# A change to a kernel

A Trainium2 kernel in Tile. Each change is traced through the code before it is run; then its result is given, and at the end why.

## The inputs

From the reference program:

~~~python
D_MODEL = 2048
BATCH = 1
SEQ = 256
DEPTH = 1
N_MEM = 256
D_MIX = 2 * D_MODEL
D_SSD = D_MIX // 2
D_SC = D_MIX - D_SSD
SSD_HEADDIM = 64
SSD_HEADS = D_SSD // SSD_HEADDIM
SSD_GROUPS = 4
SSD_STATE = 128
SSD_CONV = 4
SSD_CHUNK = 256
D_XBC = D_SSD + 2 * SSD_GROUPS * SSD_STATE
DT_MIN = 1e-3
DT_MAX = 1e-1
SC_CONV = 3
SC_GROUPS = 16
XA_HEADS = 4
XA_HEADDIM = 128
D_XA = XA_HEADS * XA_HEADDIM
D_FF = ((8 * D_MODEL + 3 * 256 - 1) // (3 * 256)) * 256
NORM_EPS = 1e-5
D_IN_PROJ = D_SSD + D_XBC + SSD_HEADS + 3 * D_SC
IN_SPLITS = [D_SSD,
             D_SSD + D_XBC,
             D_SSD + D_XBC + SSD_HEADS,
             D_SSD + D_XBC + SSD_HEADS + D_SC,
             D_SSD + D_XBC + SSD_HEADS + 2 * D_SC]
kernel_name = "hybrid_ssd_shortconv_memxattn_trunk"
~~~

The reference program's inputs, by name, type and shape:

~~~text
x: float32 [1, 256, 2048]
mem: float32 [1, 256, 2048]
norm_mix: float32 [1, 2048]
w_in: float32 [1, 2048, 11296]
ssd_conv_w: float32 [1, 4, 3072]
ssd_conv_b: float32 [1, 3072]
dt_bias: float32 [1, 32]
a_log: float32 [1, 32]
d_skip: float32 [1, 32]
ssd_norm: float32 [1, 2048]
sc_conv_w: float32 [1, 3, 2048]
sc_norm: float32 [1, 2048]
w_out: float32 [1, 4096, 2048]
mem_norm: float32 [2048]
norm_xa: float32 [1, 2048]
w_q: float32 [1, 2048, 512]
w_k: float32 [1, 2048, 512]
w_v: float32 [1, 2048, 512]
w_o: float32 [1, 512, 2048]
norm_ffn: float32 [1, 2048]
w_gate: float32 [1, 2048, 5632]
w_up: float32 [1, 2048, 5632]
w_down: float32 [1, 5632, 2048]
norm_final: float32 [2048]
~~~

## The kernel

This version passes the check below. Parts that the changes do not touch are left out, as marked.

~~~python
import concourse.bass as bass
import concourse.tile as tile
from concourse import mybir
F32 = mybir.dt.float32
F32R = mybir.dt.float32r
AF = mybir.ActivationFunctionType
ALU = mybir.AluOpType
PSUM = bass.MemoryType.PSUM
DRAM = bass.MemoryType.DRAM
T = 256
D = 2048
KT = D // 128
FF = 5632
FT = FF // 128
FN = FF // 512
SEVEN = {n: 3 if n < 10 else 2 for n in range(1, 11)}
IN_SEVEN = (4, 8, 10, 12, 14, 16, 18, 20)
OUT_GAPS = (2, 5, 4, 5)
GAPS = {0: (2, 4, 5, 4, 5, 4), 2: (2, 3, 2, 3, 2, 3, 2, 3)}
H = 32
EPS = 1e-5
NEG = -3.0e38
XSCALE = 128.0 ** -0.5
_W = [("nmix", 16), ("nmem", 16), ("nxa", 16), ("nffn", 16),
      ("nssd", 16), ("nsc", 16), ("cw", 96), ("cb", 24), ("sw", 48),
      ("dsk", 16), ("dtb", 32), ("alog", 32)]
VOFF, _o = {}, 0
for _n, _k in _W:
    VOFF[_n] = _o
    _o += _k
NV = _o
ZT, XT, BT, CT = 0, 16, 32, 36
SCOL = {"scu": 5152, "scb": 7200, "scc": 9248}
def mixer_groups():
    o = []
    for g in range(4):
        o += [("B", BT + g, g), ("C", CT + g, g)]
        z = [("z", ZT + t, t) for t in range(4 * g, 4 * g + 4)]
        x = [("xs", XT + t, t) for t in range(4 * g, 4 * g + 4)]
        o += z[0:2] + x[0:2] + z[2:4] + x[2:4]
    ssd = [o[i:i + 4] for i in range(0, 40, 4)]
    sc = [(k, n) for n in range(4) for k in ("scc", "scu", "scb")]
    return sc[0:2] + ssd[0:2] + [a for p in zip(sc[2:10], ssd[2:10]) for a in p] + sc[10:]
def out_order():
    late = (6, 7, 14, 15)
    return ([(n, c) for n in range(2) for c in range(KT) if c not in late] + [(n, c) for n in range(2) for c in late])
def in_units():
    o = []
    for n in range(2, 22, 2):
        g, u = [[("in", n + i, c) for c in range(KT // 2)] for i in range(2)]
        if n in IN_SEVEN:
            o.append([(g[0], u[0])])
            k = g[1:] + u[1:]
        else:
            k = g + u
        o += [[(a,) for a in k[i:i + 2]] for i in range(0, len(k), 2)]
    return o
def ffn_units():
    o = [[((m, 0, c),)] for h in range(2) for m in "gu" for c in range(4 * h, 4 * h + 4)]
    for n in range(1, FN):
        if n in SEVEN:
            plan = {2: ("g2 g3 g4 u2 u3 u4", "g5 g6 g7 u5 u6 u7"),
                    3: ("g3 g4 u3", "g5 u4 g6", "g7 u5 u6 u7")}[SEVEN[n]]
            for q, rest in enumerate(plan):
                o.append([(("g", n, q), ("u", n, q))])
                k = [(a[0], n, int(a[1])) for a in rest.split()]
                o += [[(a,) for a in k[i:i + 2]] for i in range(0, len(k), 2)]
        else:
            o += [[((m, n, c),), ((m, n, c + 1),)] for m in "gu" for c in range(0, KT // 2, 2)]
    return o
def down_units():
    o = []
    for n in (0, 2):
        q = len(GAPS[n])
        plain = [("d", n + i, c) for i in range(2) for c in range(q, FT // 2)]
        tail = 2 if n == 0 else 4
        for c, k in enumerate(GAPS[n]):
            o += [[(a,) for a in plain[i:min(i + 2, k)]] for i in range(0, k, 2)]
            del plain[:k]
            o.append([(("d", n, c), ("d", n + 1, c))])
        o += [[(a,) for a in plain[i:min(i + 2, len(plain) - tail)]] for i in range(0, len(plain) - tail, 2)]
        o.append([(a,) for a in plain[-tail:]])
    return o
def out_units():
    o, q = [], len(OUT_GAPS)
    plain = [("wo", n, c) for n in (2, 3) for c in range(q, KT)]
    for c, k in enumerate(OUT_GAPS):
        o += [[(a,) for a in plain[i:min(i + 2, k)]] for i in range(0, k, 2)]
        del plain[:k]
        o.append([(("wo", 2, c), ("wo", 3, c))])
    return o + [[(a,) for a in plain[i:i + 2]] for i in range(0, len(plain), 2)]
def order_of(units):
    return [k for u in units for part in u for k in part]
def stream_plan():
    p = [(("a0",), 512), (("b0",), 512)]
    p += [(("ab", kt), 1024) for kt in range(1, KT)]
    p += [(k, 1024) for k in order_of(in_units())]
    p += [(("wo", n, c), 1024) for n, c in out_order()]
    p += [(k, 1024) for k in order_of(out_units())]
    p += [((m, c), 1024) for m in "kqv" for c in range(KT // 2)]
    p += [(("o", n, c), 1024) for n in range(4) for c in range(2)]
    p += [(k, 1024) for k in order_of(ffn_units() + down_units())]
    return p
def trunk(tc, wst, vecs, xp, xtp, mp, mtp, wdt_in, nfin, outp):
# ... lines 105 to 108 left out
    for _, w in plan:
        offs.append(o)
        o += 128 * w
    from contextlib import ExitStack
    with ExitStack() as ctx:
        E = ctx.enter_context
        cp = E(tc.tile_pool(name="const", bufs=1))
        rawp = E(tc.tile_pool(name="raw", bufs=6))
        hip = E(tc.tile_pool(name="hi", bufs=4))
        lop = E(tc.tile_pool(name="lo", bufs=4))
        sp = E(tc.tile_pool(name="slots", bufs=63))
        tp = E(tc.tile_pool(name="tmp", bufs=8))
        gtp = E(tc.tile_pool(name="gate", bufs=4))
        bp = E(tc.tile_pool(name="blocks", bufs=2))
        fp = E(tc.tile_pool(name="feat", bufs=3))
        accp = E(tc.tile_pool(name="acc", bufs=4, space=PSUM))
        mscp = E(tc.tile_pool(name="msc", bufs=4, space=PSUM))
        drp = E(tc.tile_pool(name="scr", bufs=1, space=DRAM))
        E(tc.manual_schedule(engines={mybir.EngineType.PE, mybir.EngineType.SP}))
        cnt = [0]
        def nm(s):
            cnt[0] += 1
            return f"{s}{cnt[0]}"
        def slot(shape=(128, 512), dt=F32):
            return sp.tile(list(shape), dt, tag="s", name=nm("s"))
        def tmp(shape=(128, T)):
            return tp.tile(list(shape), F32, tag="t", name=nm("t"))
        def acc():
            return accp.tile([128, 512], F32, tag="a", name=nm("a"))
        def msc():
            return mscp.tile([128, 512], F32, tag="m", name=nm("m"))
        mm = nc.tensor.matmul
        act = nc.scalar.activation
        tt = nc.vector.tensor_tensor
        ts = nc.vector.tensor_scalar
        stt = nc.vector.scalar_tensor_tensor
        gtt = nc.gpsimd.tensor_tensor
        raws, his, los = {}, {}, {}
        nload, nsplit = [0], [0]
        before = {}
        def load_to(n):
            while nload[0] < min(n, len(plan)):
                i = nload[0]
                w = plan[i][1]
                for f in before.pop(i, ()):
                    f()
                r = rawp.tile([128, 1024], F32, tag="r", name=nm("r"))
                nc.sync.dma_start(r[:, :w], wst[offs[i]:offs[i] + 128 * w].rearrange("(p n) -> p n", p=128))
                raws[i] = r
                nload[0] += 1
        held, pair_parts = {}, {}
# ... lines 160 to 162 left out
        def pair_sums(key, u):
            g = held.pop(key)
            a, b = slice(0, 512), slice(512, 1024)
            f = bp.tile([128, 1024], F32, tag="b", name=nm("b"))
# ... lines 167 to 176 left out
        def split_to(n):
            while nsplit[0] < min(n, len(plan)):
# ... lines 179 to 185 left out
                h = hip.tile([128, 1024], F32R, tag="h", name=nm("h"))
                l = lop.tile([128, 1024], F32R, tag="l", name=nm("l"))
# ... lines 188 to 195 left out
        vec = cp.tile([128, NV], F32, name="vec")
        def v(name, i):
            return vec[:, VOFF[name] + i:VOFF[name] + i + 1]
        def hilo_scaled(src, gain):
            a = slot(dt=F32R)
            act(a[:, 0:T], src, AF.Identity, scale=gain)
            stt(a[:, T:], src, gain, a[:, 0:T].bitcast(F32), ALU.mult, ALU.subtract)
            return a
        def hilo(src):
            a = slot(dt=F32R)
            nc.scalar.copy(a[:, 0:T], src)
            tt(a[:, T:], src, a[:, 0:T].bitcast(F32), ALU.subtract)
            return a
        def flip(src):
            ps = msc()
            for i, a in enumerate(src):
                for tb in range(2):
                    nc.tensor.transpose(ps[:, i * T + tb * 128:i * T + tb * 128 + 128],
                                        a[:, tb * 128:tb * 128 + 128], ident)
            return ps
        def small(name):
            return cp.tile([128, 2], F32, tag=name, name=nm(name), bufs=4)
        def feature_sums(src):
            ps = flip(src)
            e = small("rv")
            n = len(src)
            with tc.high_priority():
                if n == 1:
                    nc.vector.tensor_reduce(e, ps[:, 0:T].rearrange("p (b f) -> p b f", b=2),
                                            axis=mybir.AxisListType.X, op=ALU.add)
                else:
                    nc.vector.tensor_reduce(e, ps[:, 0:n * T].rearrange("p (i b f) -> p b i f", i=n, b=2),
                                            axis=mybir.AxisListType.XY, op=ALU.add)
            return e
        def inv_rms(e, n):
            r = small("rr")
            with tc.high_priority():
                ts(e, e, 1.0 / n, EPS, ALU.mult, ALU.add)
                gtt(r, e, half[:, 0:2], op=ALU.pow)
            return r
        def bcast(r):
            ps = msc()
            for tb in range(2):
                nc.tensor.transpose(ps[:, tb * 128:tb * 128 + 128],
                                    r[:, tb:tb + 1].to_broadcast([128, 128]), ident)
            return ps
        def tok_mm(ps, key, blocks, tbs, start, stop, ks=(0, 1)):
            h, l = fin(key)
            for i in ks:
                w = slice(i * 512, i * 512 + 512)
                for tb in tbs:
                    ah, al = blocks(i, tb)
                    first = start if isinstance(start, bool) else tb in start
                    mm(ps[tb], ah, h[:, w], start=first and i == ks[0], stop=False)
                    mm(ps[tb], al, h[:, w], start=False, stop=False)
            for i in ks:
                for tb in tbs:
                    mm(ps[tb], blocks(i, tb)[0], l[:, i * 512:i * 512 + 512], start=False, stop=stop and i == ks[-1])
        def side_blocks(tiles, k0):
            def blocks(i, tb):
                a = tiles[k0 + i]
                hi, lo = a if isinstance(a, tuple) else (a[:, 0:T], a[:, T:])
                return hi[:, tb * 128:tb * 128 + 128], lo[:, tb * 128:tb * 128 + 128]
            return blocks
        def turn_blocks(src):
            t = bp.tile([128, 1024], F32, tag="b", name=nm("b"))
            for tb in range(2):
                nc.vector.transpose(t[:, tb * 512:tb * 512 + 512], src[tb])
            return t
        def scaled(accs, r, adds=None):
            o = [slot() for _ in range(2)]
            for tb in range(2):
                src = accs[tb]
                if adds is not None:
                    c, op = adds[tb]
                    tt(o[tb], src, c, op)
                    src = o[tb]
                act(o[tb], src, AF.Identity, scale=r[:, tb:tb + 1])
            return o
        def put(t):
            w = drp.tile([2, 128, 512], F32, tag="w", name=nm("w"), bufs=2)
            nc.sync.dma_start(w.rearrange("t p k -> p t k"), t.rearrange("p (t k) -> p t k", t=2))
            return w
        def get(w):
            d = fp.tile([128, 1024], F32, tag="f", name=nm("f"))
            nc.sync.dma_start(d.rearrange("p (x c) -> p x c", x=8),
                              w.rearrange("t (a i) (b c) -> (i b) (t a) c", a=4, b=4))
            return d.rearrange("p (x f j) -> p f x j", x=8, f=4)
        now = [0]
        procs = []
        ready = {}
        def step():
            alive = []
            cur = list(procs)
            procs.clear()
            for p in cur:
                try:
                    next(p)
                    alive.append(p)
                except StopIteration:
                    pass
            procs[:0] = alive
        def done(k):
            ready[k] = now[0]
        def is_ready(k):
            return ready.get(k, 1 << 30) < now[0]
        AHEAD = 6
        def unit(parts, post=None, steps=True):
            first = [index[k] for k in parts[0][0]]
            last = max([index[k] for ks, _ in parts for k in ks])
            load_to(last + AHEAD - 1)
            split_to(last + 1)
            for i, (ks, fn) in enumerate(parts):
                fn()
                if i == 0:
                    if steps:
                        step()
                    split_to(last + 3)
            load_to(last + AHEAD)
            if post is not None:
                procs.extend(post if isinstance(post, list) else [post])
            now[0] += 1
        def fin(key):
            i = index[key]
            return his[i], los.get(i)
        U = cp.tile([128, T], F32, name="U")
        ident = cp.tile([128, 128], F32, name="ident")
        half = cp.tile([128, 8], F32, name="half")
        c0 = VOFF["nmix"] + 16
        wdt = slot()
        mraw, xraw = {}, {}
        def load_pair(src, dst, i):
            t = slot()
            nc.sync.dma_start(t, src[i])
            dst[i] = t
        xraw[0] = slot()
        nc.sync.dma_start(xraw[0][:, 0:T], xp[0][:, 0:T])
# ... lines 333 to 336 left out
        def load_tok(i):
            t = slot()
            nc.sync.dma_start(t, xtp[i // 4][:, (i % 4) * 512:(i % 4) * 512 + 512])
            xtok[i] = t
        def ahead_of(i, f):
            before.setdefault(i, []).append(f)
        for p in range(1, 8):
            ahead_of(2 * p + 1, lambda p=p: load_pair(xp, xraw, p))
        for i in range(8):
            ahead_of(9 + i, lambda i=i: load_tok(i))
        ahead_of(10, lambda: nc.sync.dma_start(vec[:, c0:], vecs[:, c0:]))
        ahead_of(13, lambda: nc.sync.dma_start(wdt, wdt_in))
        load_to(2)
        nc.sync.dma_start(xraw[0][:, T:], xp[0][:, T:])
# ... lines 351 to 354 left out
        nc.gpsimd.affine_select(out=U[:, 0:128], in_=U[:, 0:128], pattern=[[1, 128]], compare_op=ALU.is_ge,
                                fill=0.0, base=0, channel_multiplier=-1)
        warm = msc()
        for _ in range(3):
            mm(warm[:, 0:T], U[:, 128:], U, start=True, stop=True)
        xn, mh = {}, {}
        scales = {}
        def prep_x(kt):
            xn[kt] = hilo_scaled(xraw[kt // 2][:, (kt % 2) * T:(kt % 2) * T + T], v("nmix", kt))
        def prep_mem(kt):
            mh[kt] = hilo_scaled(mraw[kt // 2][:, (kt % 2) * T:(kt % 2) * T + T], v("nmem", kt))
        def until(u):
            while now[0] < u:
                yield
        def scales_of(name, tok, load):
            s = cp.tile([128, 2, 4], F32, name=name + "s")
            for i in range(8):
                if load is not None:
                    load(i)
                    yield
                    yield
                while i not in tok:
                    yield
                j = tok.pop(i)
                act(j, j, AF.Square, accum_out=s[:, i // 4, i % 4:i % 4 + 1])
                yield
# ... lines 381 to 384 left out
            scales[name] = cp.tile([128, 2], F32, name=name + "r")
            nc.vector.tensor_copy(scales[name], r)
        mtok = {}
        def load_mtok(i):
            t = slot()
            nc.sync.dma_start(t, mtp[i // 4][:, (i % 4) * 512:(i % 4) * 512 + 512])
            mtok[i] = t
        def x_scales():
            yield from until(6)
            yield from scales_of("x", xtok, None)
        def mem_scales():
            yield from until(60)
            yield from scales_of("mem", mtok, load_mtok)
        dtn = cp.tile([128, 2, H], F32, name="dtn")
        nacs = cp.tile([128, 2, H], F32, name="nacs")
        scr = drp.tile([H, 384], F32, name="acsT")
# ... lines 401 to 463 left out
        def group_post(n, accs):
            t = turn_blocks(scaled(accs, scales["x"], in_corr.pop(n, None)))
            yield
            w = put(t)
            yield
            d = get(w)
            yield
            if isinstance(groups[n], tuple):
                yield from posts[groups[n][0]](groups[n][1], d)
                return
            for f, (kind, _, j) in enumerate(groups[n]):
                p = posts[kind](j, d[:, f])
                if next(p, 0) is None:
                    procs.append(p)
                if f < 3 and not (kind == "xs" and j % 2 == 0):
                    yield
        def after(k, p):
            for _ in range(k):
                yield
            yield from p
        in_corr = {}
        shared, seven_a = {}, {}
        corr = {}
        def token_sums(key, parts, wide=False):
            xy = fp.tile([128, 1024], F32, tag="f", name=nm("f"))
# ... lines 489 to 503 left out
            for i in range(2):
                h, l = [tp.tile([128, T], F32R, tag="t", name=nm("t")) for _ in range(2)]
# ... lines 506 to 509 left out
        def seven_mm(part, raw, sa, g, u, p, start, stop):
            gh, gl = fin(part[0])
            uh, ul = fin(part[1])
            t1, t2, t4 = pair_parts.pop(part[0])
            a, b = slice(0, 512), slice(512, 1024)
            for group in (((p[0], raw(0, 0), (gh[:, a], gl[:, a])), (g[0], raw(1, 0), (gh[:, b], gl[:, b]))),
                          ((p[3], sa[2], (uh[:, a], ul[:, a])), (p[1], sa[0], t1)),
                          ((p[2], sa[1], t2), (g[1], raw(1, 1), t4), (u[0], sa[3], (uh[:, b], ul[:, b])))):
                for ps, (ah, al), (bh, bl) in group:
                    mm(ps, ah, bh, start=any(ps is q for q in start), stop=False)
                    mm(ps, al, bh, start=False, stop=False)
                for ps, (ah, al), (bh, bl) in group:
                    mm(ps, ah, bl, start=False, stop=any(ps is q for q in stop))
        def first_unit(kt):
            def part(key, o, ps):
                tok_mm(ps, key, side_blocks(xn, kt - o), (0, 1), kt == 0, kt == KT - 1, (o,))
            def loads():
                if kt + 2 < KT:
                    prep_x(kt + 2)
# ... lines 529 to 531 left out
            else:
                key = ("ab", kt)
                unit([([key], lambda: (part(key, 0, first[0]), part(key, 1, first[1]), loads()))],
                     [group_post(0, first[0]), after(2, group_post(1, first[1]))] if kt == KT - 1 else None)
        first = [[f(), f()] for f in (acc, msc)]
        with tc.manual_schedule(engines={mybir.EngineType.Activation, mybir.EngineType.DVE}):
            prep_x(0)
# ... lines 539 to 548 left out
        def decay(g):
            h0 = 8 * g
            full, part = [], []
            decs[g] = full, part
            for i in range(4):
                t = slot()
                nc.scalar.dma_start(t.rearrange("p (h l) -> p h l", h=2),
                                  scr[h0 + 2 * i:h0 + 2 * i + 2, 0:T].unsqueeze(0).to_broadcast([128, 2, T]))
                full.append(t)
                if i % 2 == 0:
                    t = slot()
                    k = h0 + 2 * i
                    nc.scalar.dma_start(t.rearrange("p (h l) -> p h l", h=4),
                                      scr[k:k + 4, T:384].unsqueeze(0).to_broadcast([128, 4, 128]))
                    part.append(t)
            for i in range(4):
                t = full[i].rearrange("p (h l) -> p h l", h=2)
                nc.gpsimd.affine_select(out=t[:, :, 0:128], in_=t[:, :, 0:128], pattern=[[0, 2], [1, 128]],
                                        compare_op=ALU.is_ge, fill=NEG, base=0, channel_multiplier=-1)
                if i % 2 == 0:
                    t = part[i // 2].rearrange("p (h l) -> p h l", h=4)
                    nc.gpsimd.affine_select(out=t, in_=t, pattern=[[0, 4], [1, 128]],
                                            compare_op=ALU.is_ge, fill=NEG, base=0, channel_multiplier=-1)
            yield
            yield
            for i in range(4):
                yield
                for h in range(2):
                    b = nacs[:, :, h0 + 2 * i + h]
                    t = full[i][:, h * T:h * T + T]
                    act(t, t, AF.Exp, bias=b[:, 0:1])
                    t = part[i // 2][:, (i % 2) * T + h * 128:(i % 2) * T + h * 128 + 128]
                    act(t, t, AF.Exp, bias=b[:, 1:2])
                done(("dec", g, i))
        cbs = {}
        bct = {}
        def runs(a):
            return a.rearrange("p (x j) -> p x j", x=8)
        def conv_post(src, ct, dst, key):
            u = tmp()
            nc.scalar.copy(runs(u), src)
            a = tmp()
            act(a, u, AF.Identity, bias=v("cb", ct), scale=v("cw", 4 * ct + 3))
            for k in (2, 1, 0):
                d = 3 - k
                stt(a[:, d:], u[:, 0:T - d], v("cw", 4 * ct + k), a[:, d:], ALU.mult, ALU.add)
            act(dst, a, AF.Silu)
            done(key)
        def b_post(g, src):
            bct[g] = slot()
            conv_post(src, 16 + g, bct[g][:, 0:T], ("B", g))
            return
            yield
        def c_post(g, src):
# ... lines 603 to 605 left out
            yield
            cb = msc()
            bt, ct = bct[g][:, 0:T], bct[g][:, T:]
            mm(cb[:, 0:T], bt[:, 0:128], ct, start=True, stop=True)
# ... lines 610 to 613 left out
            for i in range(4):
                yield
                while not is_ready(("dec", g, i)):
                    yield
                t = full[i].rearrange("p (h l) -> p h l", h=2)
                tt(t, t, cs[:, 0:T].unsqueeze(1).to_broadcast([128, 2, T]), ALU.mult)
                t = part[i // 2][:, (i % 2) * T:(i % 2) * T + T].rearrange("p (h l) -> p h l", h=2)
                tt(t, t, cs[:, T:384].unsqueeze(1).to_broadcast([128, 2, 128]), ALU.mult)
                done(("S", g, i))
        yzs = {}
        def xs_post(g, j, src):
            t = 4 * g + j
            xs = slot()
            conv_post(src, t, xs[:, 0:T], ("xs", t))
            yield
            yield
            yield
            pt = msc()
            for tb in range(2):
                nc.tensor.transpose(pt[:, tb * 128:tb * 128 + 128], xs[:, tb * 128:tb * 128 + 128], ident)
            yield
            xd = xs[:, T:].rearrange("p (b h f) -> p b h f", b=2, h=2)
            tt(xd, pt[:, 0:T].rearrange("p (b h f) -> p b h f", b=2, h=2),
               dtn[:, :, 2 * t:2 * t + 2].unsqueeze(3).to_broadcast([128, 2, 2, 64]), ALU.mult)
            done(("xd", t))
            yield
            while not is_ready(("S", g, j | 1)):
                yield
            yield
            full, part = decs[g]
            yp = msc()
            f = full[j]
            q = part[j // 2]
            qo = (j % 2) * 256
            for i in range(2):
                mm(yp[64 * i:64 * i + 64, 0:T], xd[:, 0, i, :], f[:, i * T:i * T + T], start=True, stop=False)
            for i in range(2):
                mm(yp[64 * i:64 * i + 64, 128:T], xd[:, 1, i, :], q[:, qo + i * 128:qo + i * 128 + 128],
                   start=False, stop=True)
            yield
            yz = xs[:, 0:T]
            stt(yz, xs[:, 0:T], v("dsk", t), yp[:, 0:T], ALU.mult, ALU.add)
            while not is_ready(("z", t)):
                yield
            tt(yz, yz, szs[t], ALU.mult)
            yzs[t] = yz
            if g not in sst:
                sst[g] = slot()[:, 0:T]
                act(sst[g], yz, AF.Square)
            else:
                sq = tmp()
                act(sq, yz, AF.Square)
                tt(sst[g], sst[g], sq, ALU.add)
            done(("yz", t))
            if j == 3:
                yield
                yield from norm_group([(yzs[4 * g + i], v("nssd", 4 * g + i), 4 * g + i) for i in range(4)],
                                      lambda a: feature_sums([a]), sst[g], 512, ("ssd", g))
        def norm_group(items, sums, sq, n, key):
            r = inv_rms(sums(sq), n)
            yield
            yield
            rb = bcast(r)
            yield
            for src, gain, dst in items:
                y = tmp()
                stt(y, src, gain, rb[:, 0:T], ALU.mult, ALU.mult)
                a = hilo(y)
                ys[dst] = a[:, 0:T], a[:, T:]
                if dst % 2:
                    yield
            done(key)
        sst = {}
        szs = {}
        def z_post(t, src):
            sz = slot()[:, 0:T]
            act(runs(sz), src, AF.Silu)
            szs[t] = sz
            done(("z", t))
            return
            yield
        scc, scv = {}, {}
        def pair(a):
            return a, a.rearrange("p (f x j) -> p f x j", f=2, x=8)
        def scc_post(n, src):
            scc[n] = src
            return
            yield
        def scu_post(n, src):
            c = scc.pop(n)
            scv[n] = [slot() for _ in range(2)]
            for i in range(2):
                u, ur = pair(gtp.tile([128, 512], F32, tag="g", name=nm("u")))
                tt(ur, src[:, 2 * i:2 * i + 2], c[:, 2 * i:2 * i + 2], ALU.mult)
                yield
                for f in range(2):
# ... lines 710 to 712 left out
                    for k in (1, 0):
                        d = 2 - k
                        stt(a[:, d:], b[:, 0:T - d], v("sw", 3 * j + k), a[:, d:], ALU.mult, ALU.add)
                yield
        def scb_post(n, src):
            sq = []
            for i in range(2):
                a, ar = pair(scv[n][i])
                tt(ar, ar, src[:, 2 * i:2 * i + 2], ALU.mult)
                q = gtp.tile([128, 512], F32, tag="g", name=nm("q"))
                act(q, a, AF.Square)
                sq.append(q)
            yield
            tt(sq[0], sq[0], sq[1], ALU.add)
            s = tmp()
            tt(s, sq[0][:, 0:T], sq[0][:, T:], ALU.add)
            t = tmp()
            nc.vector.transpose(t, s)
            e = cp.tile([128, 8], F32, tag="ge", name=nm("ge"), bufs=2)
            nc.vector.tensor_reduce(e, runs(t), axis=mybir.AxisListType.X, op=ALU.add)
            ts(e, e, 1.0 / 128, EPS, ALU.mult, ALU.add)
            r = cp.tile([128, 8], F32, tag="gr", name=nm("gr"), bufs=2)
            gtt(r, e, half, op=ALU.pow)
            yield
            rb = tmp()
            nc.vector.transpose(runs(rb), r.unsqueeze(2).to_broadcast([128, 8, 32]))
            for i in range(2):
                y = gtp.tile([128, 512], F32, tag="g", name=nm("y"))
                for f in range(2):
                    c = slice(f * T, f * T + T)
                    stt(y[:, c], scv[n][i][:, c], v("nsc", 4 * n + 2 * i + f), rb, ALU.mult, ALU.mult)
                hi, lo = slot(dt=F32R), slot(dt=F32R)
                nc.scalar.copy(hi, y)
                tt(lo, y, hi.bitcast(F32), ALU.subtract)
                for f in range(2):
                    c = slice(f * T, f * T + T)
                    ys[16 + 4 * n + 2 * i + f] = hi[:, c], lo[:, c]
                yield
        posts.update({"B": b_post, "C": c_post, "z": z_post, "scc": scc_post, "scu": scu_post, "scb": scb_post,
                      "xs": lambda t, src: xs_post(t // 4, t % 4, src)})
        def in_post(n, p):
            c11, c21, c12, c22 = [slot() for _ in range(4)]
            nc.scalar.copy(c11, p[0])
            tt(c22, p[2], c11, ALU.subtract)
            tt(c12, p[1], c22, ALU.add)
            tt(c21, p[3], c22, ALU.add)
            tt(c22, p[1], c21, ALU.add)
            in_corr[n] = (c11, ALU.add), (c21, ALU.subtract)
            in_corr[n + 1] = (c12, ALU.add), (c22, ALU.add)
        iaccs = {}
        def in_mm(part):
            _, n, c = part[0]
            if len(part) == 2:
                g, u, p = iaccs[n], iaccs[n + 1], shared["in", n]
                seven_mm(part, side_blocks(xn, 2 * c), seven_a["in", c], g, u, p,
                         p + [g[0], g[1], u[0]], p)
                return
            start = c == 0
            if n - n % 2 in IN_SEVEN:
                start = (1,) if n % 2 and c == 1 else False
            tok_mm(iaccs[n], part[0], side_blocks(xn, 2 * c), (0, 1), start, c == KT // 2 - 1)
        for parts in in_units():
            keys = [k for part in parts for k in part]
            for _, n, c in keys:
                if n not in iaccs:
                    iaccs[n] = [acc(), acc()]
                    if len(parts[0]) == 2 and n % 2:
                        shared["in", n - 1] = [msc() for _ in range(4)]
                if c == 1:
                    for one in [] if isinstance(groups[n], tuple) else groups[n]:
                        if one[0] == "B" and one[2] > 0:
                            procs.append(decay(one[2]))
            _, n, c = keys[-1]
            quiet = len(parts[0]) == 2
            post = [group_post(k[1], iaccs[k[1]]) for k in keys if k[2] == KT // 2 - 1]
            unit([(list(part), lambda part=part: in_mm(part)) for part in parts], None, not quiet)
            for q in post:
                next(q)
                procs.append(q)
            if len(parts[0]) == 2:
                in_post(n - 1, shared["in", n - 1])
        res = [[None] * 4 for _ in range(2)]
        def load_res(tb, n):
            res[tb][n] = slot()
            nc.sync.dma_start(res[tb][n], xtp[tb][:, n * 512:n * 512 + 512])
        for n in range(4):
            for tb in range(2):
                ahead_of(index[("wo", n, 10 + 2 * tb)], lambda tb=tb, n=n: load_res(tb, n))
        def add_to_res(n, accs, sums):
            for tb in range(2):
                h = res[tb][n]
                tt(h, accs[tb], h, ALU.add)
                j = gtp.tile([128, 512], F32, tag="g", name=nm("j"))
                act(j, h, AF.Square, accum_out=sums[:, tb, n:n + 1])
        def gained(src, gain, t):
            a = slot(dt=F32R)
            hi, lo = a[:, 0:T], a[:, T:]
            if len(src.shape) == 3:
                hi, lo = [o.rearrange("p (x j) -> p x j", x=8) for o in (hi, lo)]
            act(hi, src, AF.Identity, scale=v(gain, t))
            stt(lo, src, v(gain, t), hi.bitcast(F32), ALU.mult, ALU.subtract)
            return a
        def wait(k):
            for _ in range(k):
                yield
        def to_features(n, gain, dst, steps=(1, 1, 1)):
            if steps is None:
                for i in range(2):
                    ps = msc()
                    for f in (2 * i, 2 * i + 1):
                        for tb in range(2):
                            nc.tensor.transpose(ps[:, (f % 2) * T + tb * 128:(f % 2) * T + tb * 128 + 128],
                                                res[tb][n][:, f * 128:f * 128 + 128], ident)
                    for f in (2 * i, 2 * i + 1):
                        dst[4 * n + f] = gained(ps[:, (f % 2) * T:(f % 2) * T + T], gain, 4 * n + f)
                return
            t = turn_blocks([res[tb][n] for tb in range(2)])
            yield from wait(steps[0])
            w = put(t)
            yield from wait(steps[1])
            d = get(w)
            yield from wait(steps[2])
            for f in range(4):
                dst[4 * n + f] = gained(d[:, f], gain, 4 * n + f)
        def token_scale(name, sums, factor=None):
            e = small("rv")
            with tc.high_priority():
                nc.vector.tensor_reduce(e, sums, axis=mybir.AxisListType.X, op=ALU.add)
            r = inv_rms(e, D)
            out = cp.tile([128, 2], F32, name=name)
            ts(out, r, 1.0 if factor is None else factor, None, ALU.mult)
            return out
        def p_post(n, p, first=None):
            x, y = [fp.tile([128, 1024], F32, tag="f", name=nm("f")) for _ in range(2)]
# ... lines 847 to 852 left out
            corr[n] = {("g", 0): (c11, ALU.add), ("g", 1): (c21, ALU.subtract),
                       ("u", 0): (c12, ALU.add), ("u", 1): (c22, ALU.add)}
            if first is not None:
                for i, m in enumerate("gu"):
                    for tb in range(2):
# ... lines 858 to 863 left out
        h1s = cp.tile([128, 2, 4], F32, name="h1s")
        xa = {}
        def wo_post(n, accs):
            add_to_res(n, accs, h1s)
            if n == 0:
                act(small("rv"), half[:, 0:2], AF.Exp)
            if n == 3:
                xa["sc"] = token_scale("xsc", h1s, XSCALE)
            yield from to_features(n, "nxa", h1g)
        def mem_pair(p):
            load_pair(mp, mraw, p)
            procs.append(after(1, mem_post(p)))
        def mem_post(p):
            for kt in (2 * p, 2 * p + 1):
                prep_mem(kt)
            mraw.pop(p)
            return
            yield
        for p in range(8):
            ahead_of(index[("wo", 3, 2 * p)], lambda p=p: mem_pair(p))
        waccs = {}
        for n, c in out_order()[::2]:
# ... lines 886 to 890 left out
        def side_parts(tiles, c):
            o = [tiles[2 * c + k] for k in range(2)]
            return [a if isinstance(a, tuple) else (a[:, 0:T], a[:, T:]) for a in o]
# ... lines 894 to 907 left out
        for i, parts in enumerate(units_o):
# ... lines 909 to 925 left out
            unit([(list(part), lambda part=part: columns_mm(
                part, waccs, side_blocks(ys, 2 * part[0][2]), begun_o, part[0][2] == len(OUT_GAPS) - 1,
                part[0] == ("wo", 3, KT - 1))) for part in parts], post or None)
        def heads(accs, r, dst, steps=(1, 1, 1)):
            t = turn_blocks(scaled(accs, r))
            yield from wait(steps[0])
            w = put(t)
            yield from wait(steps[1])
            d = get(w)
            yield from wait(steps[2])
            with tc.high_priority():
                for i in range(2):
# ... lines 938 to 945 left out
        for m, tiles in (("k", mh), ("q", h1g)):
# ... lines 947 to 951 left out
            def last_mm(tb):
                for k in (last, last + 1):
                    tok_mm(accs, (m, k), side_blocks(tiles, 2 * k), (tb,), False, k == last + 1)
# ... lines 955 to 958 left out
        def head(a, h):
            return a[h // 2][:, (h % 2) * T:(h % 2) * T + T]
        def scores(h):
# ... lines 962 to 965 left out
            mx = cp.tile([128, 2], F32, tag="mx", name=nm("mx"), bufs=2)
# ... lines 967 to 970 left out
            sm = cp.tile([128, 2], F32, tag="sm", name=nm("sm"), bufs=2)
# ... lines 972 to 978 left out
        def turn(h):
            p, pt = ps_[h], msc()
            for mb in range(2):
                for lb in range(2):
                    nc.tensor.transpose(pt[:, mb * T + lb * 128:mb * T + lb * 128 + 128],
                                        p[:, lb * T + mb * 128:lb * T + mb * 128 + 128], ident)
            pts[h] = slot()
            with tc.high_priority():
                if h % 2 == 0:
                    nc.vector.tensor_copy(pts[h], pt)
                else:
                    nc.scalar.copy(pts[h], pt)
        def values(h):
            op = msc()
            for mb in range(2):
                mm(op[:, 0:T], Vs[mb][:, h * 128:h * 128 + 128], pts[h][:, mb * T:mb * T + T],
                   start=mb == 0, stop=mb == 1)
            os_[h] = hilo(op[:, 0:T])
        h2g = {}
        h2s = cp.tile([128, 2, 4], F32, name="h2s")
        ff = {}
        parked = drp.tile([2, 4, 128, 512], F32, name="parked")
        def park(n):
            yield from wait(12)
            for tb in range(2):
                nc.sync.dma_start(parked[tb, n], res[tb][n])
                yield
        def unpark(tb, n):
            res[tb][n] = slot()
            nc.sync.dma_start(res[tb][n], parked[tb, n])
# ... lines 1009 to 1011 left out
        def o_post(n, accs):
            add_to_res(n, accs, h2s)
            if n == 3:
                ff["r"] = token_scale("fscale", h2s)
            procs.append(park(n))
            if n == 0:
                yield
            yield from to_features(n, "nffn", h2g, None if n == 0 else (4, 1, 0) if n == 1 else (6, 2, 1))
        vacc = [acc(), acc()]
        def v_mm(k):
            unit([([("v", k)], lambda: tok_mm(vacc, ("v", k), side_blocks(mh, 2 * k), (0, 1), k == 0, False))])
        def ahead(key, n=2):
            load_to(index[key] + AHEAD)
            split_to(index[key] + n)
# ... lines 1026 to 1058 left out
        def whole(m, n, tb, ps):
            if n not in SEVEN:
                return ps
            c, op = corr[n][m, tb]
            tt(c, ps, c, op)
            return c
        def g_post(n, accs):
            while "r" not in ff:
                yield
            gate[n] = []
            for tb in range(2):
                s = gtp.tile([128, 512], F32, tag="g", name=nm("g"))
                act(s, whole("g", n, tb, accs[tb]), AF.Silu, scale=ff["r"][:, tb:tb + 1])
                gate[n].append(s)
# ... lines 1073 to 1091 left out
        def part_mm(part):
            m, n, c = part[0]
            if len(part) == 2:
                g, u, p = faccs["g", n], faccs["u", n], shared[n]
                seven_mm(part, side_blocks(h2g, 2 * c), seven_a[c], g, u, p,
                         p + [g[0], g[1], u[0]] if c == 0 else [], p if c == SEVEN[n] - 1 else [])
                return
            start = c == 0
            if n in SEVEN:
                start = (1,) if (m, c) == ("u", SEVEN[n]) else False
            tok_mm(faccs[m, n], part[0], side_blocks(h2g, 2 * c), (0, 1), start, c == KT // 2 - 1)
        for i, parts in enumerate(ffn_units()):
# ... lines 1104 to 1122 left out
        ss = cp.tile([128, 2, 5], F32, name="ss")
        pre = cp.tile([128, 2], F32, name="pre")
        fr = cp.tile([128, 2], F32, name="fr")
        gain = []
        def load_gain(n):
            t = slot()
            nc.sync.dma_start(t, nfin[n:n + 1, :].to_broadcast([128, 512]))
            gain.append(t)
        for n in range(4):
            before.setdefault(index[("d", 0, 9 + 2 * n)], []).append(lambda n=n: load_gain(n))
        def d_evac(n, tb, ps):
            h = res[tb][n]
            tt(h, ps, h, ALU.add)
            j = gtp.tile([128, 512], F32, tag="g", name=nm("j"))
            act(j, h, AF.Square, accum_out=ss[:, tb, n:n + 1])
            tt(h, h, gain[n], ALU.mult)
        def d_post(n, accs):
            for tb in range(2):
                d_evac(n, tb, accs[tb])
            if n == 2:
                nc.vector.tensor_reduce(pre, ss[:, :, 0:3], axis=mybir.AxisListType.X, op=ALU.add)
                ts(pre, pre, 1.0 / D, EPS, ALU.mult, ALU.add)
            return
            yield
        def d_sums(tb, ps):
            h, j = res[tb][3], gtp.tile([128, 512], F32, tag="g", name=nm("j"))
            for i in range(2):
                c = slice(i * T, i * T + T)
                tt(h[:, c], ps[:, c], h[:, c], ALU.add)
                act(j[:, c], h[:, c], AF.Square, accum_out=ss[:, tb, 3 + i:4 + i])
        def d_scale(tb):
            r = fr[:, tb:tb + 1]
            stt(r, ss[:, tb, 3:4], 1.0 / D, pre[:, tb:tb + 1], ALU.mult, ALU.add)
            stt(r, ss[:, tb, 4:5], 1.0 / D, r, ALU.mult, ALU.add)
            gtt(r, r, half[:, 0:1], op=ALU.pow)
        def d_out(tb):
            r = fr[:, tb:tb + 1]
            def store(q, n):
                q.dma_start(outp[tb][:, n * 512:n * 512 + 512], res[tb][n])
# ... lines 1162 to 1171 left out
        def d_last(tb, ps):
            engines = {mybir.EngineType.Activation, mybir.EngineType.DVE, mybir.EngineType.Pool}
            with tc.manual_schedule(engines=engines):
                d_sums(tb, ps)
                d_scale(tb)
                d_out(tb)
        def d_blocks(key):
            hi, lo = gs[key[2]]
            def blocks(i, tb):
                o = slice(i * T + tb * 128, i * T + tb * 128 + 128)
                return hi[:, o], lo[:, o]
            return blocks
        def d_mm(ps, key, tbs, start, stop):
            tok_mm(ps, key, d_blocks(key), tbs, start, stop)
        def d_halves(ps, key):
            tok_mm({1: ps}, key, d_blocks(key), (1,), False, False, (0,))
            h, l = fin(key)
            ah, al = d_blocks(key)(1, 1)
            for i in range(2):
                c, w = slice(i * T, i * T + T), slice(512 + i * T, 512 + i * T + T)
                mm(ps[:, c], ah, h[:, w], start=False, stop=False)
                mm(ps[:, c], ah, l[:, w], start=False, stop=False)
                mm(ps[:, c], al, h[:, w], start=False, stop=i == 1)
# ... lines 1195 to 1209 left out
        def last_mm(n, tb, tail):
            for key in tail:
                if n == 3 and tb == 1 and key == tail[-1]:
                    d_halves(daccs[n][1], key)
                else:
                    d_mm(daccs[n], key, (tb,), False, key == tail[-1])
            if n == 3:
                d_last(tb, daccs[n][tb])
        units = down_units()
        sums_at = {}
        for i, parts in enumerate(units):
            if len(parts[0]) == 2 and parts[0][0] != ("d", 0, 0):
                sums_at.setdefault(max(0, i - 2), []).append(parts[0][0])
        for i, parts in enumerate(units):
# ... lines 1224 to 1244 left out
def _pairs(a):
    import numpy as np
    return np.ascontiguousarray(a.T.reshape(8, 2, 128, T).transpose(0, 2, 1, 3).reshape(8, 128, 512))
def _turned(a):
    import numpy as np
    n, rest = a.shape[0] // 512, a.shape[1:]
    return np.moveaxis(a.reshape((n, 4, 4, 32) + rest), 1, 3).reshape((n * 512,) + rest)
def _rest_turned(a):
    import numpy as np
    return np.concatenate([a[:512], _turned(a[512:])])
def _to_turn(a):
    import numpy as np
    n, rest = a.shape[0] // 512, a.shape[1:]
    return np.moveaxis(a.reshape((n, 4, 32, 4) + rest), 3, 1).reshape((n * 512,) + rest)
def _quads(a):
    n, rest = a.shape[0] // 512, a.shape[1:]
    return a.reshape((n, 4, 4, 32) + rest).swapaxes(1, 2).reshape((n * 512,) + rest)
def _sc_quads(a):
    import numpy as np
    return np.concatenate([a[:2048], _quads(a[2048:])])
def _cols(a):
    import numpy as np
    a = np.asarray(a)
    n = a.shape[0] // 128
    return a.reshape(n, 128, -1).transpose(1, 0, 2).reshape(128, -1)
# ... lines 1270 to 1303 left out
def _vectors(i):
    import numpy as np
    g = {k: np.asarray(a) for k, a in i.items() if a.ndim <= 3}
    part = {
        "nmix": _cols(g["norm_mix"][0]), "nmem": _cols(g["mem_norm"]), "nxa": _cols(_turned(g["norm_xa"][0])),
        "nffn": _cols(_rest_turned(g["norm_ffn"][0])), "nssd": _cols(g["ssd_norm"][0]),
        "nsc": _cols(_quads(g["sc_norm"][0])), "cw": _cols(g["ssd_conv_w"][0].T), "cb": _cols(g["ssd_conv_b"][0]),
        "sw": _cols(_quads(g["sc_conv_w"][0].T)), "dsk": _cols(np.repeat(g["d_skip"][0], 64)),
        "dtb": np.broadcast_to(g["dt_bias"][0], (128, H)), "alog": np.broadcast_to(g["a_log"][0], (128, H)),
    }
    return np.ascontiguousarray(np.concatenate([part[n] for n, _ in _W], axis=1))
def pack(inputs):
    import numpy as np
    return {
        "in_w_dram": _weights(inputs),
        "in_v_dram": _vectors(inputs),
        "in_x_dram": _pairs(np.asarray(inputs["x"])[0]),
        "in_xt_dram": np.ascontiguousarray(np.asarray(inputs["x"]).reshape(2, 128, D)),
        "in_m_dram": _pairs(np.asarray(inputs["mem"])[0]),
        "in_mt_dram": np.ascontiguousarray(np.asarray(inputs["mem"]).reshape(2, 128, D)),
        "in_dt_dram": np.ascontiguousarray(_cols(np.asarray(inputs["w_in"])[0][:, 5120:5152])),
        "in_nfin_dram": np.ascontiguousarray(np.asarray(inputs["norm_final"]).reshape(4, 512)),
    }
def build(nc, shapes):
    aps = [nc.dram_tensor(n, s, F32, kind="ExternalInput").ap() for n, s in shapes.items()]
    out = nc.dram_tensor("out_0_dram", (2, 128, D), F32, kind="ExternalOutput").ap()
    with tile.TileContext(nc) as tc:
        trunk(tc, *aps, out)
def kernel(**inputs):
    import numpy as np
    import concourse.bacc as bacc
    from concourse.bass_utils import run_bass_kernel_spmd
    arrays = pack(inputs)
    nc = bacc.Bacc("TRN2", target_bir_lowering=False, num_devices=1, dynamic_dma_scratch_size=1024)
    build(nc, {n: a.shape for n, a in arrays.items()})
    r = run_bass_kernel_spmd(nc, [arrays], core_ids=[0])
    o = np.asarray(r.results[0]["out_0_dram"])
    return np.ascontiguousarray(o.reshape(1, T, D))
~~~

## The check

Each version is built for the chip and then run in the instruction-level simulator with its race detector on. The run must end, and the outputs must be finite and agree with the reference within bounds. A version can fail by a data race, a semaphore race, a deadlock, NaN or inf, wrong values, a read of memory that it has not written, or a refusal by the build. The simulator fills memory that was never written with NaN and refuses most reads of bytes that still belong to an earlier tile. Tile gives a tile its slot at its first write; tiles of one tag take their slots in the order in which the code first writes them, while other ready work may be reordered; a deadlock over slots is found when the kernel is built.

## Change 1, to the kernel above

~~~diff
--- before.py
+++ after.py
@@ -14,7 +14,7 @@
 FT = FF // 128
 FN = FF // 512
 SEVEN = {n: 3 if n < 10 else 2 for n in range(1, 11)}
-IN_SEVEN = (4, 8, 10, 12, 14, 16, 18, 20)
+IN_SEVEN = (2, 4, 8, 10, 12, 14, 16, 18, 20)
 OUT_GAPS = (2, 5, 4, 5)
 GAPS = {0: (2, 4, 5, 4, 5, 4), 2: (2, 3, 2, 3, 2, 3, 2, 3)}
 H = 32
@@ -48,12 +48,9 @@
     o = []
     for n in range(2, 22, 2):
         g, u = [[("in", n + i, c) for c in range(KT // 2)] for i in range(2)]
-        if n in IN_SEVEN:
-            o.append([(g[0], u[0])])
-            k = g[1:] + u[1:]
-        else:
-            k = g + u
-        o += [[(a,) for a in k[i:i + 2]] for i in range(0, len(k), 2)]
+        k = g[1:] + u[1:] if n in IN_SEVEN else g + u
+        plain = [[(a,) for a in k[i:i + 2]] for i in range(0, len(k), 2)]
+        o += plain[:2] + ([[(g[0], u[0])]] if n in IN_SEVEN else []) + plain[2:]
     return o
 def ffn_units():
     o = [[((m, 0, c),)] for h in range(2) for m in "gu" for c in range(4 * h, 4 * h + 4)]
@@ -675,9 +672,12 @@
             yield
             rb = bcast(r)
             yield
+            normed = []
             for src, gain, dst in items:
                 y = tmp()
                 stt(y, src, gain, rb[:, 0:T], ALU.mult, ALU.mult)
+                normed.append((y, dst))
+            for y, dst in normed:
                 a = hilo(y)
                 ys[dst] = a[:, 0:T], a[:, T:]
                 if dst % 2:
@@ -759,31 +759,32 @@
             tt(c22, p[1], c21, ALU.add)
             in_corr[n] = (c11, ALU.add), (c21, ALU.subtract)
             in_corr[n + 1] = (c12, ALU.add), (c22, ALU.add)
-        iaccs = {}
+        iaccs, begun_i = {}, set()
         def in_mm(part):
             _, n, c = part[0]
             if len(part) == 2:
                 g, u, p = iaccs[n], iaccs[n + 1], shared["in", n]
+                begins = [(g[0], (n, 0)), (g[1], (n, 1)), (u[0], (n + 1, 0))]
                 seven_mm(part, side_blocks(xn, 2 * c), seven_a["in", c], g, u, p,
-                         p + [g[0], g[1], u[0]], p)
+                         p + [q for q, k in begins if k not in begun_i], p)
+                begun_i.update(k for _, k in begins)
                 return
-            start = c == 0
-            if n - n % 2 in IN_SEVEN:
-                start = (1,) if n % 2 and c == 1 else False
+            start = tuple(tb for tb in range(2) if (n, tb) not in begun_i)
+            begun_i.update([(n, 0), (n, 1)])
             tok_mm(iaccs[n], part[0], side_blocks(xn, 2 * c), (0, 1), start, c == KT // 2 - 1)
         for parts in in_units():
             keys = [k for part in parts for k in part]
             for _, n, c in keys:
                 if n not in iaccs:
                     iaccs[n] = [acc(), acc()]
-                    if len(parts[0]) == 2 and n % 2:
-                        shared["in", n - 1] = [msc() for _ in range(4)]
                 if c == 1:
                     for one in [] if isinstance(groups[n], tuple) else groups[n]:
                         if one[0] == "B" and one[2] > 0:
                             procs.append(decay(one[2]))
             _, n, c = keys[-1]
             quiet = len(parts[0]) == 2
+            if quiet:
+                shared["in", n - 1] = [msc() for _ in range(4)]
             post = [group_post(k[1], iaccs[k[1]]) for k in keys if k[2] == KT // 2 - 1]
             unit([(list(part), lambda part=part: in_mm(part)) for part in parts], None, not quiet)
             for q in post:
~~~

### Trace

1. The hunks in order.
- `IN_SEVEN` gains 2: groups 2 and 3 now take the paired path (`seven_mm`, four `msc` tiles, four `in_post` slots, `in_corr`).
- `in_units`: the paired unit moves from first to third place in its pair of groups; the weight stream (`raw`, `hi`, `lo`, tag "b" in `pair_sums`) follows through `order_of`.
- `norm_group`: four tag "t" tiles are written before the first `hilo`; the yields move to the second loop.
- `in_mm`: `start` flags for the tag "a" banks come from `begun_i`.
- `shared["in", n - 1]`: the four tag "m" tiles are created per quiet unit.

2. Unit order. For n = 2, k is (2,1)..(2,7),(3,1)..(3,7). The units are [(2,1),(2,2)], [(2,3),(2,4)], the pair ((2,0),(3,0)), [(2,5),(2,6)], [(2,7),(3,1)], [(3,2),(3,3)], [(3,4),(3,5)], [(3,6),(3,7)]. That is 8 units, the same count as a plain pair (16 keys, 2 each), so `until(60)` and later indices keep their meaning. Only n = 6 stays plain. All 16 keys appear once, and `stream_plan` reads the same `in_units`. This assumes `_weights` follows the plan; those lines are left out.

3. Does each accumulator start exactly once? At (2,1), `start` is (0,1), and `tok_mm` sets it on both g banks at `i == ks[0]`. At (2,2) to (2,4) it is (). In the pair, (2,0) and (2,1) are in `begun_i`, so start is p + [u[0]]. In `seven_mm`, g[0] and g[1] accumulate onto bits set over all 512 columns; u[0] starts at its single appearance. At (3,1), only (3,1) is missing, so start is (1,) and u[1] starts there. For n = 6, (6,0) and (7,0) each start both banks. Each tile has its own bank, so no start clears another's bits. The stop at `c == KT // 2 - 1` still falls on the last key of each group. The flags are right on every trip.

4. Names. In a quiet unit `keys[-1]` is (n+1, 0), so `shared["in", n - 1]` has the even key that `in_mm` reads, and it is set before `unit`. `in_post` fills `in_corr` at the third unit; `group_post` pops it at the fifth and eighth. `decay` fires at `c == 1`: in the first unit for an even group (before, the second in the paired groups), in the fifth for an odd one. The groups holding a B with index above 0 are ssd[2], ssd[5], ssd[7], at positions 5, 11, 15. All are odd, and they stay in the fifth unit, so the timing of `decay` is unchanged. `seven_a["in", 0]` is built in omitted lines; the key is the same, but its first use comes 14 units earlier.

5. Tag "a", 4 slots. The u tiles of pair n are first written at unit 3 (u[0]) and unit 5 (u[1]); the g tiles at unit 1. The g tiles need the slots of the previous pair's g, evacuated by `next(q)` at that pair's unit 5. The u tiles need the previous u, evacuated by `scaled` at its unit 8, which is written earlier in the code. For n = 2, the g tiles take the two slots `first[0]` did not use, since `first[1]` is `msc`. No cycle on this tag.

6. Tag "m", 4 slots, and the pair needs all four. Tiles of one tag are first written in code order, and PE runs in written order under `manual_schedule`. So the pair hangs if an earlier "m" tile has an access written after `seven_mm`. Formerly the quiet unit directly followed unit 8; now it follows two stepping units. Tiles that live across a yield:
- `pt` in `xs_post`: written, one yield, then read by `tt(xd, ...)`.
- `yp`: written, one yield, then read by `stt(yz, ...)`.
- `rb` in `norm_group`: written, one yield, then read; now all four reads sit in one step, where before they spanned two. This shortens the hold.
If such a tile is written in the step of unit 2, its reader is written in the step of unit 4, after the pair.

7. Would that close a cycle? Suppose `pt` holds a slot. p[2], the last p to be written, waits for that slot. The reader `tt(xd, ...)` is on VectorE, which is outside the manual set here, and depends only on the transposes and `dtn`. It can be issued ahead of `in_post`, unless it needs a slot whose order is behind `in_post`. `xd` and `yz` live in the already written `xs` slot, so these two readers need none. The `rb` readers need tag "t" tiles, so they depend on earlier "t" tiles being freed. With `hilo` between them, four `stt` would still fit in 8 "t" slots.

8. Does it occur? A group posted after unit 8 runs `put` in step 1, `get` in step 2, and its posts from step 4 (unit 3 is quiet). A group posted after unit 5 runs put 6, get 7, f = 0 at 8, f = 1 at 1', f = 2 at 2'. Even positions: 2 is ssd[0], and 4, 6, ... 18 are short-convolution tuples, 20 too. For ssd[0] = B0, C0, z0, z1: B at 8, C's first part at 1', and its `cb = msc()` at 2' or later. `cb` is written and presumably copied to `cs` in lines 610 to 613, which are left out. Where the next pair has a quiet unit, an odd group's xs posts start at steps 4' to 6', with `pt` three steps on (7' to 1''), `xd` at most 2'', and `yp` some steps later, so `yp` or `rb` may straddle the quiet unit. By step 7 those likely release without waiting on the pair.

9. n = 2 in particular. `first[1]` holds two "m" tiles. `after(2, group_post(1, ...))` is queued after the last first unit: steps 1 and 2 are the two empty yields, and `scaled` on `first[1]` is written in the third step. Unit 3 is quiet, so that step falls in unit 4, after `seven_mm` and `in_post(2)`. Lines 529 to 531 and 539 to 548 are left out; on the printed lines no step lies between. The pair needs four "m" slots while `first[1]` holds two. Those are released by `act(o[tb], src, ...)` in `scaled`, with `o = [slot() ...]` of tag "s". These tiles are first written after c11, c22, c12, c21 of `in_post`, also tag "s". `tt(c22, p[2], c11, ...)` reads p[2]. p[2] is the fourth p written (order p[0], p[3], p[1], p[2]) and needs a slot held by `first[1]`. Chain: p[1] and p[2] wait on the release of `first[1]`; that waits on the first write of `o`; that waits in tag order on c22; c22 waits on p[2]. The cycle closes.

10. Recount of the generator: `after(2, p)` yields twice, so the first `next` stops at yield 1, the second at yield 2, and the third enters p. Units 1 and 2 give one `step()` each (`if i == 0`). The third comes too late by one.

11. Remaining: tag "t" with four live y tiles of 8, each freed by its `hilo`, is tighter but shows no cycle. No new operand kind appears, and no pool grows.

12. Weighing. Flags, names and values trace clean. The slot cycle of step 9 is fixed by code order and would be found at build, before any run. It vanishes only if omitted lines after `first` add a step before the in-projection loop. Forecast: deadlock over the "m" and "s" tags at the first paired unit.

Verdict before the run: it deadlocks (chance of passing: 35 in 100).

### Result

The version deadlocked.

~~~text
DeadlockException: Deadlock detected!
Tile h163_771 (needed by I-773, InstTensorCopy from kernel.py::188) is waiting for a slot of tag 'h' of pool 'hi' (bufs=4); all of that tag's slots are held by h137_678, h147_725, h149_729, h161_767.
Tile m144_700 (needed by I-716, InstMatmult from kernel.py::516) is waiting for a slot of tag 'm' of pool 'msc' (bufs=4); all of that tag's slots are held by m12_126, m13_127, m143_699, m145_701.
If the tiles on a line above must be live at the same time, raise bufs= for their tag or give some of them another tag.
  line 1339, in kernel: build(nc, {n: a.shape for n, a in arrays.items()})
  line 1331, in build: with tile.TileContext(nc) as tc:
~~~

## Trying a fix

Step 9 found it: `m12_126` and `m13_127` are `first[1]`; `m144_700` is `p[2]`. `m143_699` and `m145_701` are `p[1]` and `p[3]`, whose readers need `c22`; `p[0]` was already released. `scaled` on `first[1]` must be written before the pair, one step earlier.

~~~diff
--- before.py
+++ after.py
@@ -530,5 +530,5 @@
                 key = ("ab", kt)
                 unit([([key], lambda: (part(key, 0, first[0]), part(key, 1, first[1]), loads()))],
-                     [group_post(0, first[0]), after(2, group_post(1, first[1]))] if kt == KT - 1 else None)
+                     [group_post(0, first[0]), after(1, group_post(1, first[1]))] if kt == KT - 1 else None)
         first = [[f(), f()] for f in (acc, msc)]
         with tc.manual_schedule(engines={mybir.EngineType.Activation, mybir.EngineType.DVE}):
~~~

With `after(1, ...)` the second step, in unit 2, writes `scaled` on `first[1]`, so its slots precede `c11` and both banks free before the pair. `scu` still follows `scc` by one step, and the two "b" tiles rotate through `put`. The risk is a later pair that the first deadlock hid: an `rb` read after a quiet unit may need "t" tiles whose release waits on "s" slots behind `in_post`. Chance of passing: 77 in 100.

The patched version passed the check.

The run confirms that one `step()` less of delay breaks the cycle; the patched version was not run on a chip. It cures the fault: `scaled` on `first[1]` is now written in unit 2, so it no longer waits for the pair. It gives up one step of the stagger between groups 0 and 1 and nothing of the change. The later deadlock that the forecast feared did not appear.

## Why change 1 failed

The rule that decides is the check's: tiles of one tag are first written in the order in which the code writes them. A reader that must free an "m" slot for the pair may therefore not need an "s" tile that comes after one depending on a tile of the pair that still waits for that slot: here `o` comes after `c22`, which needs `p[2]`.

Before the change, groups 2 and 3 were plain and the first pair came at unit 9, so eight units had already given the third step that `after(2, ...)` needs.

On a chip. The build stops while the instructions are being ordered, so no program exists and nothing reaches a chip.

The trace in hindsight. Steps 9 and 10 decided it, with the real cause. False steps:
- Step 4, "14 units earlier": unit 9 to unit 3 is 6.
- Step 6, "the pair needs all four": p[0] is freed by the c11 copy, so three suffice, and a single older "m" tile read after `seven_mm` does not by itself hang the pair; step 7's "p[2]... waits for that slot" and step 9's "needs four" repeat this.
- Step 9, "p[1] and p[2] wait on the release of `first[1]`": only p[2] does; p[1] likely holds p[0]'s slot.

Steps 2, 4, 8 and 9 rested on left-out lines. The deadlock settles step 12's doubt: no hidden step released `first[1]` in time. Step 8's claim that `yp` and `rb` release at later pairs agrees with the patched version, which keeps every pair third and passed.

To carry over. When a unit that takes several slots of a small PSUM tag moves earlier, count the generator steps to find which older tiles of that tag have readers written after it. Then check whether those readers' output tiles follow, in tag order, a tile that depends on a result of the moved unit which still waits for one of those slots.
